# A change to a kernel

A Trainium2 kernel in Tile. Each change is traced through the code before it is run; then its result is given, and at the end why.

## The inputs

From the reference program:

~~~python
D_MODEL = 1024
BATCH = 1
SEQ = 256
DEPTH = 2
N_HEADS = 16
HEAD_DIM = D_MODEL // N_HEADS
D_FF = 4 * D_MODEL
N_A_LAYERS = DEPTH // 2
N_B_LAYERS = DEPTH - N_A_LAYERS
MOBA_BLOCK = 256
MOBA_TOPK = 3
MOBA_Q_CHUNK = 16
FOX_Q_BLOCK = 128
RMS_EPS = 1e-6
NEG_INF = -1e30
DEPTH_2 = 1
EXPAND = 2
D_MIX = EXPAND * D_MODEL
D_SSD = D_MIX // 2
D_MLA = D_MIX - D_SSD
SSD_HEAD_DIM = 64
SSD_HEADS = D_SSD // SSD_HEAD_DIM
SSD_GROUPS = 2
SSD_HPG = SSD_HEADS // SSD_GROUPS
SSD_STATE = 128
CONV_WIDTH = 4
CHUNK = 128
MLA_HEADS = 8
QK_NOPE = 64
QK_ROPE = 32
QK_DIM = QK_NOPE + QK_ROPE
V_HEAD = D_MLA // MLA_HEADS
Q_LORA = 384
KV_LORA = 256
ROPE_THETA = 10000.0
Q_BLOCK = 128
D_FF_2 = 2816
N_MOD = 9
EPS = 1e-6
D_CONV = D_SSD + 2 * SSD_GROUPS * SSD_STATE
IN_WIDTHS = (D_SSD, D_SSD, SSD_GROUPS * SSD_STATE, SSD_GROUPS * SSD_STATE,
             SSD_HEADS, Q_LORA, KV_LORA, QK_ROPE)
D_IN_PROJ = sum(IN_WIDTHS)
IN_SPLITS = tuple(int(v) for v in np.cumsum(IN_WIDTHS)[:-1])
def setup_inputs(seed=0):
    out = dict(first_inputs(seed))
    for name, value in second_inputs(seed + 1).items():
        if name != "x":
            out[name + "_2"] = value
    return out
def setup_inputs(seed=0):
    import zlib
    import numpy as np
    out = dict(_drawn_inputs(seed))
    spreads = {}
    factors = {'attn_norm': 8.0,
     'kv_norm': 8.0,
     'mlp_norm': 3.275,
     'final_norm': 2.708,
     'conv_b_2': 7.442,
     'd_skip_2': 7.442,
     'ssd_norm_w_2': 3.302,
     'q_norm_w_2': 8.0,
     'kv_norm_w_2': 3.142,
     'mla_norm_w_2': 3.257,
     'norm_ffn2_2': 3.438}
    for name, (base, spread) in spreads.items():
        noise = np.random.default_rng([zlib.crc32(name.encode()), seed]).standard_normal(out[name].shape)
        drawn = base * np.exp(spread * noise) if base else spread * noise
        out[name] = __import__('jax').numpy.asarray(drawn.astype(out[name].dtype))
    for name, factor in factors.items():
        out[name] = (out[name] * factor).astype(out[name].dtype)
    return out
~~~

## The kernel

This version passes the check below. Parts that the changes do not touch are left out, as marked.

~~~python
import math
from contextlib import ExitStack
import concourse.bass as bass
import concourse.tile as tile
from concourse import mybir
from concourse._compat import with_exitstack
from concourse.bass_isa import ReduceOp
F32 = mybir.dt.float32
F32R = mybir.dt.float32r
I32 = mybir.dt.int32
AF = mybir.ActivationFunctionType
OP = mybir.AluOpType
AX = mybir.AxisListType
S = 256
D = 1024
H = 16
NEG = -1e30
EPS = 1e-6
TP = 128
F2 = 2816
D_CONV = 1536
INV_FREQ = [10000.0 ** (-i / 16.0) for i in range(16)]
@with_exitstack
def kernel_body(ctx: ExitStack, tc: tile.TileContext, a: dict, out: bass.AP):
    nc = tc.nc
    PE, ACT, DVE, POOL = nc.tensor, nc.scalar, nc.vector, nc.gpsimd
    def pool(name, bufs, **kw):
        return ctx.enter_context(tc.tile_pool(name=name, bufs=bufs, **kw))
    WB, RB = 5, 5
    const = pool("const", 1)
# ... lines 31 to 37 stand in the diff
    trp = pool("trp", 4)
    cbp = pool("cbp", 3)
    dram = pool("dram", 1, space=bass.MemoryType.DRAM)
    psa = pool("psa", 4, space=bass.MemoryType.PSUM)
    psm = pool("psm", 4, space=bass.MemoryType.PSUM)
    ctx.enter_context(tc.manual_schedule())
    def acc_ps(shape=(TP, 512)):
        return psa.tile(list(shape), F32, tag="acc", name="acc")
    def mm_ps(shape=(TP, 512)):
        return psm.tile(list(shape), F32, tag="mm", name="mm")
# ... lines 48 to 55 stand in the diff
        return ap.bitcast(F32)
    def tok(t):
        return slice(t * TP, (t + 1) * TP)
    def cols(s):
        return slice(s * 512, (s + 1) * 512)
    sides = []
    def start(gen):
        s = [gen, 1]
        sides.append(s)
        return s
    def advance(s):
        try:
            s[1] = next(s[0]) or 1
        except StopIteration:
            sides.remove(s)
    def tick():
        for s in list(sides):
            s[1] -= 1
            if s[1] <= 0:
                advance(s)
    def finish(*some):
        while any(s in sides for s in some):
# ... lines 78 to 83 stand in the diff
    ada_order = [(None, j, half, kk) for j in range(9) for half in range(2) for kk in range(4)]
    mixed = {"rate": 0.0, "due": 0.0}
    def slab(w, r0, nk, c0, n, gain=None, m=None):
        m = m or max(1, 1024 // n)
        got = []
        for k in range(0, nk, m):
            j = min(m, nk - k)
            plan.append((w, r0 + k * TP, j, c0, n, None if gain is None else gain[k:k + j]))
            got.append(len(plan) - 1)
            mixed["due"] += mixed["rate"]
            if mixed["due"] >= 1 and ada_order:
                mixed["due"] -= 1
                plan.append(ada_order.pop(0))
        return got
    def load_ahead(most=RB):
        while at["dma"] < min(len(plan), at["prep"] + most):
            e = plan[at["dma"]]
            if e[0] is None:
                j, half, kk = e[1:]
                raw = rawp.tile([TP, 2, 512], F32, tag="raw", name="raw")
                src = a["w_ada_2"][0, kk * 256:(kk + 1) * 256, j * D + half * 512:j * D + half * 512 + 512]
# ... lines 105 to 111 left out
    def prepare():
        i = at["prep"]
        raw, e = ready.pop(i), plan[i]
        at["prep"] += 1
        if e[0] is None:
# ... lines 117 to 121 left out
        if gain is None:
            ACT.copy(hi, raw)
            DVE.tensor_tensor(lo, raw, f(hi), op=OP.subtract)
        else:
            for k in range(m):
                ACT.mul(hi[:, k], raw[:, k], gain[k])
                DVE.scalar_tensor_tensor(out=lo[:, k], in0=raw[:, k], scalar=gain[k], in1=f(hi[:, k]),
                                         op0=OP.mult, op1=OP.subtract)
        ready[i] = [(hi[:, k], lo[:, k]) for k in range(m)]
        at["live"] += 1
    def take(i):
        load_ahead()
        more = 1
        while at["prep"] < len(plan) and (at["prep"] <= i or (more and at["live"] < WB)):
            if at["prep"] > i and plan[at["prep"]][0] is not None:
# ... lines 137 to 140 left out
    def done(i):
        ready.pop(i)
        at["live"] -= 1
    def by_t(xT, t):
        return [(x[0][:, j, tok(t)], x[1][:, j, tok(t)]) for x in xT for j in range(4)]
    def part(p, xs, ws, first, last):
        for n, ((xh, xl), (wh, wl)) in enumerate(zip(xs, ws)):
            PE.matmul(p, lhsT=xh, rhs=wh, start=first and n == 0, stop=False)
            PE.matmul(p, lhsT=xh, rhs=wl, start=False, stop=False)
            PE.matmul(p, lhsT=xl, rhs=wh, start=False, stop=last and n == len(ws) - 1)
    def by_token(idx, xs, ps, first=True, last=True, token_first=False, after=None, before=None):
# ... lines 152 to 154 left out
        for n, t in order:
            if before is not None:
# ... lines 157 to 161 left out
            if after is not None and n == len(idx) - 1:
                after(t)
            tick()
    def by_feature(idx, xT, ps, before=None):
        k = 0
        for i in idx:
            if before is not None:
                before(k)
            for wh, wl in take(i):
                xh, xl = (z[:, k % 4, :] for z in xT[k // 4])
                for n in range(2 * len(ps)):
                    c = slice(n * TP, (n + 1) * TP)
                    o = ps[n // 2][:, n % 2, :]
                    PE.matmul(o, lhsT=wh[:, c], rhs=xh, start=k == 0 and n % 2 == 0, stop=False)
                    PE.matmul(o, lhsT=wh[:, c], rhs=xl, start=False, stop=False)
                    PE.matmul(o, lhsT=wl[:, c], rhs=xh, start=False, stop=k == 7 and n % 2 == 1)
# ... lines 178 to 182 left out
    def pair(tag, shape=(TP, 512)):
        return sb(tag, shape, F32R, tag + "h"), sb(tag, shape, F32R, tag + "l")
    def split(hi, lo, src):
        ACT.copy(hi, src)
        DVE.tensor_tensor(lo, src, f(hi), op=OP.subtract)
    def transposed_into(hi, lo, blocks):
        p = mm_ps((TP, len(blocks), TP))
        for j, b in enumerate(blocks):
            PE.transpose(p[:, j, :], b, ident)
# ... lines 192 to 198 left out
    def new_xT():
        return [pair("x", (TP, 4, S)) for _ in range(2)]
    def into_xT(xT, t, s, bl):
# ... lines 202 to 204 left out
        transposed_into(hi[:, :, tok(t)], lo[:, :, tok(t)], bl)
    def hidden_part(q):
        hi, lo = pair("m", (TP, 2, S))
# ... lines 208 to 212 left out
        junk = sb("ra", name="junk")
# ... lines 214 to 228 left out
        POOL.tensor_tensor(y, v, minus_half, op=OP.pow)
# ... lines 230 to 232 left out
    def row_bc(src, n, dst, queue=None):
        (queue or nc.gpsimd).dma_start(dst, src.unsqueeze(0).to_broadcast([TP, n]))
        return dst
# ... lines 236 to 238 left out
        DVE.tensor_scalar(q, e, 2.0, None, op0=OP.add)
        DVE.reciprocal(q, q)
        DVE.tensor_tensor(z, e, q, op=OP.mult)
        DVE.tensor_tensor(q, z, z, op=OP.mult)
# ... lines 243 to 246 left out
        DVE.scalar_tensor_tensor(out=r, in0=r, scalar=1.0, in1=z, op0=OP.add, op1=OP.mult)
        DVE.tensor_scalar(r, r, 2.0, None, op0=OP.mult)
        return r
    ident = const.tile([TP, TP], F32)
    POOL.memset(ident, 0.0)
    POOL.affine_select(out=ident, in_=ident, pattern=[[-1, TP]], compare_op=OP.not_equal,
                       fill=1.0, base=0, channel_multiplier=1)
    minus_half = const.tile([TP, 1], F32)
    POOL.memset(minus_half, -0.5)
    h = [res.tile([TP, D], F32, name=f"h{t}") for t in range(2)]
    def columns(n, parts, queue):
        rows = sb("ra", (TP, TP), name="rows")
        r = 0
        for src in parts:
            m = src.shape[0]
            queue.dma_start(rows[r:r + m, :], src)
            r += m
        c = const.tile([TP, n], F32, name=f"cols{n}")
        p = mm_ps((TP, n))
        PE.transpose(p, rows[0:n, :], ident[0:n, 0:n])
# ... lines 267 to 271 left out
    for t in range(2):
        nc.sync.dma_start(h[t][:, cols(0)], a["x"][0, tok(t), cols(0)])
    g_attn = [col_list(cols0, 0, 8), col_list(cols0, 8, 8)]
    cols1 = const.tile([TP, 24], F32)
    cols2 = const.tile([TP, 89], F32)
# ... lines 277 to 288 left out
    def plan_hidden(ups, w_down, cuts, rate):
        up, down = [], []
        for j in range(len(cuts) + 1):
            mixed["rate"] = rate if 0 < j < len(cuts) - 1 else 0.0
            if j < len(cuts):
                c0, n = cuts[j]
                up.append([slab(w, 0, 8, c0, n, g, m=2 if n == 512 else 4) for w, g in ups])
            if j > 0:
                c0, n = cuts[j - 1]
                down.append([slab(w_down, c0, n // TP, s * 512, 512) for s in range(2)])
        mixed.update(rate=0.0, due=0.0)
        return up, down
    MLP_CUTS = [(j * 512, 512) for j in range(8)]
# ... lines 302 to 304 left out
    A0 = plan_attention([(wq, n * D, g_attn[0]) for n in range(3)], a["w_o"][0])
    M0 = plan_hidden([(a["w_up"][0], g_mlp[0])], a["w_down"][0], MLP_CUTS, 0.5)
    A1 = plan_attention([(a["fox_w_q"][0], 0, g_attn[1]), (a["w_kv"], 0, g_kv), (a["w_kv"], D, g_kv)], a["w_o"][1])
# ... lines 308 to 310 left out
    X = {"dt": slab(w_in, 0, 8, 2560, 400), "ckv": slab(w_in, 0, 8, 2960, 288, m=2),
         "bc": slab(w_in, 0, 8, D + 1024, 512)}
    for hf in range(2):
        X["uq", hf] = slab(a["w_uq_2"][0], 0, 3, hf * 384, 384, col_list(cols2, 60, 3))
        for q in range(2):
            X["ukv", hf, q] = slab(a["w_ukv_2"][0], 0, 2, hf * 768 + q * 384, 384, col_list(cols2, 63, 2))
    for g in range(2):
        X["xs", g] = slab(w_in, 0, 8, D + g * 512, 512)
    for g in range(2):
        X["z", g] = slab(w_in, 0, 8, g * 512, 512)
    for n, (r0, c) in enumerate(((D, 73), (D + 512, 77), (0, 65), (512, 69))):
        for s in range(2):
            X["out", n, s] = slab(w_out, r0, 4, s * 512, 512, col_list(cols2, c, 4))
# ... lines 324 to 326 left out
    for t in range(2):
        nc.sync.dma_start(h[t][:, cols(1)], a["x"][0, tok(t), cols(1)])
    load_ahead()
    ones = const.tile([TP, TP], F32)
    POOL.memset(ones, 1.0)
    upper = const.tile([TP, TP], F32)
    POOL.affine_select(out=upper, in_=ones, pattern=[[1, TP]], compare_op=OP.is_ge,
                       fill=0.0, base=0, channel_multiplier=-1)
    after = const.tile([TP, TP], F32)
    POOL.affine_select(out=after, in_=ones, pattern=[[-1, TP]], compare_op=OP.is_gt,
                       fill=0.0, base=0, channel_multiplier=1)
    dist = const.tile([TP, S], F32)
    POOL.iota(dist, pattern=[[-1, S]], base=TP, channel_multiplier=1, allow_small_or_imprecise_dtypes=True)
    POOL.affine_select(out=dist, in_=dist, pattern=[[-1, S]], compare_op=OP.is_ge, fill=1e32,
                       base=TP, channel_multiplier=1)
    mask = const.tile([TP, S], F32)
    POOL.memset(mask, 0.0)
    POOL.affine_select(out=mask, in_=mask, pattern=[[-1, S]], compare_op=OP.is_ge, fill=NEG,
                       base=TP, channel_multiplier=1)
    ada = {}
    def ada_begin(n):
        acc = adap.tile([TP, 512], F32, tag="ada", name="ada")
        for q in range(2):
            i = 2 * n + q
            POOL.tensor_scalar(acc[:, q * 256:(q + 1) * 256], b_ada, ident[:, i:i + 1], None, op0=OP.mult)
        return acc
    def ada_step(raw, j, half, kk):
        n = 2 * j + half
        if kk == 0:
            if half == 0:
                ada[j] = dram.tile([1, D], F32, name=f"mod{j}")
            ada["acc"] = ada.pop("next", None) or ada_begin(n)
        acc = ada["acc"]
        for i in range(2):
            k = 2 * kk + i
            DVE.scalar_tensor_tensor(out=acc, in0=raw[:, i, :], scalar=c_act[:, k:k + 1], in1=acc,
                                     op0=OP.mult, op1=OP.add)
        if kk == 2 and n < 17:
            ada["next"] = ada_begin(n + 1)
        if kk == 3:
            POOL.partition_all_reduce(acc, acc, TP, ReduceOp.add)
            row = acc[0:1, :]
            if j in (2, 8):
                POOL.tensor_scalar(row, row, 0.5, None, op0=OP.mult)
            nc.gpsimd.dma_start(ada[j][:, cols(half)], row)
    norm2 = [a["norm_ffn1_2"][0], a["norm_mix_2"][0], a["norm_ffn2_2"][0]]
    def modulation(j):
# ... lines 374 to 388 stand in the diff
                t, nh = halves_[s - 1][:2]
                pr, sm = ex.pop(s - 1)
                p = mm_ps((TP, nh * (t + 1), TP))
                for i in range(nh):
                    for kb in range(t + 1):
                        PE.transpose(p[:, i * (t + 1) + kb, :], pr[:, i, kb * TP:(kb + 1) * TP], ident)
                o = sb("pT", (TP, nh * (t + 1), TP))
                ACT.copy(o, p)
                rs = tt((TP, nh), "rs")
# ... lines 398 to 418 stand in the diff
                give(waiting.pop(0), halves_, pT, values, put)
            yield 1
    def give(i, halves_, pT, values, put):
        t, nh = halves_[i][:2]
        o_T, rs = pT.pop(i)
        vs = values(i)
        n = vs[0][0].shape[1]
        o = mm_ps((TP, nh, n))
        for j in range(nh):
            for kb in range(t + 1):
                PE.matmul(o[:, j, :], lhsT=o_T[:, j * (t + 1) + kb, :], rhs=vs[j][kb], start=kb == 0, stop=kb == t)
        put(i, o, rs)
    HALVES = [(0, 4, 0, 0), (0, 4, 0, 1), (1, 2, 0, 0), (1, 2, 0, 1), (1, 2, 4, 0), (1, 2, 4, 1)]
    def heads_attention(g, q, k, v, bias, mixT):
        mix = [None, None]
        def head(i, j):
            return HALVES[i][2] + HALVES[i][3] + 2 * j
        def scores(i):
            t, nh, h0, half = HALVES[i]
            got = [mm_ps((TP, nh, (t + 1) * TP)) for _ in range(2)]
            for j in range(nh):
                blk, b = divmod(h0 // 2 + j, 2)
# ... lines 441 to 447 stand in the diff
            if bias is None:
                d = dist if t == 1 else dist[:, TP:S]
                for j in range(nh):
                    slope = 2.0 ** (-8.0 * (8 * g + head(i, j) + 1) / H)
# ... lines 452 to 461 stand in the diff
        def put(i, o, rs):
            t, nh, h0, e = HALVES[i]
            if mix[t] is None:
                mix[t] = sb("rb", (TP, 8, 64), name="mix")
            DVE.tensor_tensor(mix[t][:, h0 + e:h0 + 2 * nh:2, :], o, rs.unsqueeze(2).to_broadcast([TP, nh, 64]),
                              op=OP.mult)
        def run():
            yield from attention(HALVES, scores, biased, values, put, lambda: len(v) == 2, 3 if g == 0 else 2)
            for t in range(2):
                mixT[t] += transposed(blocks(mix[t].rearrange("p a b -> p (a b)")), "m")
                yield 1
        return run()
    def attention_layer(layer, ids, xT, vs, chains, next_chain):
        rstd, rrow = [], []
        def before(t, k):
            finish(chains[t][k // 4])
        def roots():
            for t in range(2):
                rstd.append(rsqrt(vs[t][0]))
            yield 1
            ys = []
            for t in range(2):
                y = sb("ra", (TP, TP), name="rstdb")
                DVE.tensor_copy(y, rstd[t].to_broadcast([TP, TP]))
                ys.append(y)
            yield 1
            p = mm_ps((TP, S))
            for t in range(2):
                PE.transpose(p[:, tok(t)], ys[t], ident)
            r = sb("rr", (TP, S), name="rrow")
            ACT.copy(r, p)
            rrow.append(r)
        def values(g, v):
            ps = [acc_ps() for _ in range(2)]
            rt = []
            def before0(t, k):
                if g == 0:
# ... lines 499 to 504 stand in the diff
                for u in (range(2) if g == 0 else (t,)):
                    if g == 0 and u == 0:
                        finish(*rt)
                    o = sb("q", name="vtok")
                    ACT.mul(o, ps[u], rstd[u])
                    v.append(o)
            by_token(ids["v", g], lambda t: by_t(xT, t), ps, before=before0, after=evacuate)
        def queries(n, g):
            ps = [acc_ps((TP, 2, S)) for _ in range(2)]
            by_feature(ids[n, g], xT, ps)
            got = []
            for p in ps:
                o = sb("q", (TP, 2, S), name=n + "T")
                DVE.tensor_tensor(o, p, rrow[0].unsqueeze(1).to_broadcast([TP, 2, S]), op=OP.mult)
                got.append(o)
# ... lines 520 to 537 stand in the diff
        acc = [[acc_ps() for _ in range(2)] for _ in range(2)]
        for s in range(2):
            by_token(ids["o", 0, s], lambda t: mixT[0][t], [acc[t][s] for t in range(2)], last=False)
        finish(chain1)
        def update(t, s):
            DVE.tensor_tensor(h[t][:, cols(s)], acc[t][s], h[t][:, cols(s)], op=OP.add)
            next_chain(t, s)
        token_first([ids["o", 1, s] for s in range(2)], lambda t: mixT[1][t], acc, False, update, True)
    def token_first(ids, xs, acc, first, update, by_half=False):
        for t, s in ((0, 0), (1, 0), (0, 1), (1, 1)) if by_half else ((0, 0), (0, 1), (1, 0), (1, 1)):
            n = 0
            for i in ids[s]:
# ... lines 550 to 554 left out
                if i == ids[s][-1]:
                    update(t, s)
                tick()
    def raw_chain(xT, ss, vs):
        chains = [[None, None], [None, None]]
        def chain(t, s):
            if s == 0:
                ss[t] = tt((TP, 2), "ss")
            square_sum(ss[t], s, h[t][:, cols(s)], D)
            yield 2
            into_xT(xT, t, s, blocks(h[t][:, cols(s)]))
            if s == 1:
                vs[t].append(total(ss[t], 2, EPS))
# ... lines 568 to 571 left out
        xT, vs = [], [[], []]
        chains, go = raw_chain(xT, [None, None], vs)
        return xT, vs, chains, go
    def hidden(plans, cuts, up, update, by_half=False):
# ... lines 576 to 578 left out
        for j in range(len(cuts) + 1):
# ... lines 580 to 585 left out
            elif j == len(cuts):
                token_first(downs[j - 1], by_block(made), acc, False, lambda t, s: update(t, s, acc[t][s]),
                            by_half)
            made = new
    def mlp(layer, plans, xT, vs, chains, next_chain, between=lambda j: None, by_half=True):
        r2 = [None, None]
        def up(j, ids):
            between(j)
            ps = [mm_ps((TP, 2, S)) for _ in range(2)]
            def before(k):
                if j == 0:
                    finish(chains[0][k // 4], chains[1][k // 4])
            by_feature(ids[0], xT, ps, before)
            if j == 0:
                for t in range(2):
                    r2[t] = tt((TP, 1), "r2")
                    DVE.reciprocal(r2[t], vs[t][0])
            hT = []
            for p in ps:
                r = sb("ra", (TP, 2, S), name="relu")
                ACT.activation(out=r, in_=p, func=AF.Relu)
                q = sb("rb", (TP, 2, S), name="sq")
                DVE.tensor_tensor(q, r, p, op=OP.mult)
                hT += hidden_part(q)
            return hT
        def update(t, s, p):
            DVE.scalar_tensor_tensor(out=h[t][:, cols(s)], in0=p, scalar=r2[t], in1=h[t][:, cols(s)],
                                     op0=OP.mult, op1=OP.add)
# ... lines 614 to 619 stand in the diff
            PE.matmul(p, lhsT=wf[0][:, k], rhs=xh, start=k == 0, stop=False)
            PE.matmul(p, lhsT=wf[0][:, k], rhs=xl, start=False, stop=False)
            PE.matmul(p, lhsT=wf[1][:, k], rhs=xh, start=False, stop=k == 7)
        fT = sb("ra", (H, S), name="fT")
        ACT.copy(fT, p)
        yield 1
        p = mm_ps((TP, 2, H))
        y = tt((TP, 2, H), "fy")
        for t in range(2):
            PE.transpose(p[:, t, :], fT[:, tok(t)], ident[0:H, 0:H])
        for t in range(2):
            DVE.scalar_tensor_tensor(out=y[:, t, :], in0=p[:, t, :], scalar=rstd[t], in1=bf_bc,
                                     op0=OP.mult, op1=OP.add)
        e = tt((TP, 2, H), "fe")
        DVE.scalar_tensor_tensor(out=e, in0=y, scalar=-1.0, in1=y, op0=OP.mult, op1=OP.min)
        ACT.activation(out=e, in_=e, func=AF.Exp)
        yield 1
# ... lines 637 to 681 stand in the diff
    b_ada = const.tile([TP, 256], F32)
    sin = const.tile([TP, 2, 16], F32)
    cos = const.tile([TP, 2, 16], F32)
    wf = [const.tile([TP, 8, H], F32R, name=n) for n in ("wfh", "wfl")]
    def fill_columns(c, parts):
        rows = sb("rb", (TP, TP), name="rows")
        r = 0
        for src in parts:
# ... lines 690 to 699 stand in the diff
        nc.gpsimd.dma_start(b_ada[0:36, :], a["b_ada_2"].rearrange("o (k p) -> (o k) p", p=256))
        by_row = [a["conv_w_2"][0].rearrange("w (k p) -> (w k) p", p=TP)] + \
            [a[n][0].rearrange("(k p) -> k p", p=TP)
             for n in ("conv_b_2", "q_norm_w_2", "kv_norm_w_2", "ssd_norm_w_2", "mla_norm_w_2", "c_2")]
        yield from fill_columns(cols1, [a["mlp_norm"].rearrange("l (k p) -> (l k) p", p=TP),
                                        a["kv_norm"].rearrange("(k p) -> k p", p=TP)])
        raw = sb("rb", (TP, 8, H), name="wf")
        nc.gpsimd.dma_start(raw, a["w_f"].rearrange("(k p) f -> p k f", p=TP))
        for n, t in (("b_f", bf_bc), ("dt_bias_2", dtb_bc), ("a_log_2", a_bc), ("d_skip_2", ds_bc)):
            row_bc(a[n] if n == "b_f" else a[n][0], H, t)
        pos_i = tt((TP, 2), "pos_i", I32)
        nc.gpsimd.dma_start(pos_i, a["positions_2"].rearrange("o (t p) -> p (o t)", p=TP))
        POOL.tensor_tensor(raw, raw, cols1[:, 16:24].unsqueeze(2).to_broadcast([TP, 8, H]), op=OP.mult)
        POOL.tensor_copy(wf[0], raw)
        POOL.tensor_tensor(wf[1], raw, f(wf[0]), op=OP.subtract)
        yield from fill_columns(cols2, by_row)
        POOL.tensor_scalar(cols2[:, 0:60], cols2[:, 0:60], 0.5, None, op0=OP.mult)
        pos = tt((TP, 2), "pos")
        POOL.tensor_copy(pos, pos_i)
        freq = tt((TP, 16), "freq")
        for i in range(16):
            POOL.memset(freq[:, i:i + 1], INV_FREQ[i])
        ang = tt((TP, 2, 16), "ang")
        turns = tt((TP, 2, 16), "turns")
        DVE.tensor_tensor(ang, pos.unsqueeze(2).to_broadcast([TP, 2, 16]),
                          freq.unsqueeze(1).to_broadcast([TP, 2, 16]), op=OP.mult)
        DVE.tensor_scalar(turns, ang, 1.0 / (2 * math.pi), 12582912.0, op0=OP.mult, op1=OP.add)
        DVE.tensor_scalar(turns, turns, 12582912.0, None, op0=OP.subtract)
        p1, p2 = 6.28125, 2029.0 / 2 ** 20
        for c in (p1, p2, 2 * math.pi - p1 - p2):
            DVE.scalar_tensor_tensor(out=ang, in0=turns, scalar=-c, in1=ang, op0=OP.mult, op1=OP.add)
# ... lines 731 to 734 left out
        DVE.scalar_tensor_tensor(out=ang, in0=ang, scalar=-1.0, in1=ang, op0=OP.mult, op1=OP.max)
        DVE.tensor_scalar(ang, ang, -1.0, math.pi / 2, op0=OP.mult, op1=OP.add)
        ACT.activation(out=cos, in_=ang, func=AF.Sin)
        ACT.activation(out=a_bc, in_=a_bc, func=AF.Exp)
    def modulated(xT, t, src, r, shift, gain):
        ys = []
        for s in range(2):
            y = sb("rb", name="hn")
            DVE.scalar_tensor_tensor(out=y, in0=src[s], scalar=r, in1=gain[:, cols(s)], op0=OP.mult, op1=OP.mult)
            ys.append(y)
        for s in range(2):
            DVE.tensor_tensor(ys[s], ys[s], shift[:, cols(s)], op=OP.add)
# ... lines 747 to 749 left out
    def add_gated(acc, t, s, gate):
        y = sb("ra", name="gated")
        DVE.tensor_tensor(y, acc, gate[:, cols(s)], op=OP.mult)
        DVE.tensor_tensor(h[t][:, cols(s)], h[t][:, cols(s)], y, op=OP.add)
    def norm_chain(shift, gain):
        xT, ss, chains = [], [None, None], [None, None]
        def rest(t):
# ... lines 757 to 759 left out
            yield from modulated(xT, t, halves(h[t]), r, shift, gain)
        def go(t, s):
            if s == 0:
                ss[t] = tt((TP, 2), "ss")
            square_sum(ss[t], s, h[t][:, cols(s)], D)
# ... lines 765 to 767 left out
    def two_norms_chain(fin, shift, gain):
        xT, ss, su, u, chains = [], [None, None], [None, None], [[], []], [None, None]
        def rest(t):
            yield 1
            v, w = total(ss[t], 2, EPS), total(su[t], 2, 0.0)
            DVE.scalar_tensor_tensor(out=w, in0=v, scalar=EPS, in1=w, op0=OP.mult, op1=OP.add)
            rr, r = rsqrt(w), rsqrt(v)
            yield 1
            yield from modulated(xT, t, u[t], rr, shift, gain)
            for s in range(2):
                DVE.tensor_scalar(h[t][:, cols(s)], u[t][s], r, None, op0=OP.mult)
        def go(t, s):
            if s == 0:
                ss[t], su[t] = tt((TP, 2), "ss"), tt((TP, 2), "su")
            y = sb("rb", name="u")
            DVE.tensor_tensor(y, h[t][:, cols(s)], fin[:, cols(s)], op=OP.mult)
            square_sum(ss[t], s, h[t][:, cols(s)], D)
            square_sum(su[t], s, y, D)
            u[t].append(y)
# ... lines 787 to 789 left out
    def ffn(plans, xT, chains, gate, next_chain, between):
        pending = []
        def first_up(ids):
            parts = [pair("m", (TP, 2, S)) for _ in range(2)]
            sg = []
            def gates(t):
                x = sb("ra", name="sg")
                ACT.activation(out=x, in_=ps[t], func=AF.Silu)
                sg.append(x)
            def chain(t, q):
                yield 1
                for i, (hi, lo) in enumerate(parts):
                    transposed_into(hi[:, :, tok(t)], lo[:, :, tok(t)], blocks(q)[2 * i:2 * i + 2])
            def products(t):
                q = sb("rb", name="gu")
                DVE.tensor_tensor(q, sg[t], ps[t], op=OP.mult)
                pending.append(start(chain(t, q)))
            ps = [mm_ps() for _ in range(2)]
            by_token(ids[0], lambda t: by_t(xT, t), ps, token_first=True,
                     before=lambda t, k: finish(chains[t]), after=gates)
            ps = [mm_ps() for _ in range(2)]
            by_token(ids[1], lambda t: by_t(xT, t), ps, token_first=True, after=products)
            return [(hi[:, j, :], lo[:, j, :]) for hi, lo in parts for j in range(2)]
        def up(j, ids):
# ... lines 814 to 817 left out
            ps = [mm_ps((TP, 2, S)) for _ in range(n // S)]
            by_feature(ids[0], xT, ps)
            sg = []
            for p in ps:
                x = sb("ra", (TP, 2, S), name="sg")
# ... lines 823 to 829 left out
                q = sb("rb", (TP, 2, S), name="gu")
# ... lines 831 to 833 left out
        def update(t, s, p):
            add_gated(p, t, s, gate() if callable(gate) else gate)
            next_chain(t, s)
# ... lines 837 to 852 left out
    def mixer(xT, chains, gate, next_chain, between):
# ... lines 854 to 886 left out
            x = sb("rb", (TP, 384), name="cq")
# ... lines 888 to 892 left out
            x = sb("rb", (TP, 288), name="ckv")
# ... lines 894 to 913 left out
                th = sb("ra", (TP, 2, S), name="th")
# ... lines 915 to 917 left out
        cT = sb("m", (TP, 2, S), name="cT")
# ... lines 919 to 922 left out
            xf = [sb("rb", (TP, 2, S), name="xf") for _ in range(2)]
# ... lines 924 to 952 left out
                x = sb("rb", (TP, 4, 96), name="qtok")
# ... lines 954 to 956 left out
            ktok = [sb("rb", (TP, 4, 96), name="ktok") for _ in range(2)]
# ... lines 958 to 968 left out
        halves_ = [(0, 4, 0), (0, 4, 4)] + [(1, 2, g) for g in range(0, 8, 2)]
        ym = [big(name="ym") for _ in range(2)]
        ymT, yT = [[], []], [[], []]
        def scores(i):
            t, nh, g = halves_[i]
            p = mm_ps((TP, nh, (t + 1) * TP))
            for j in range(nh):
                hf, hd = divmod(g + j, 4)
                for kb in range(t + 1):
                    PE.matmul(p[:, j, tok(kb)], lhsT=qT[t][hf][0:96, hd, :], rhs=kT[kb][hf][0:96, hd, :],
                              start=True, stop=True)
            return {i: p}
        def biased(i, pr, sc):
            t, nh, g = halves_[i]
            mk = (mask[:, TP:S] if t == 0 else mask).unsqueeze(1).to_broadcast([TP, nh, (t + 1) * TP])
            DVE.tensor_tensor(pr, sc, mk, op=OP.add)
            return 1.0 / math.sqrt(96.0)
        def values(i):
            t, nh, g = halves_[i]
            return [[v[kb][(g + j) // 4][:, (g + j) % 4, :] for kb in range(t + 1)] for j in range(nh)]
        def put(i, o, rs):
            t, nh, g = halves_[i]
# ... lines 991 to 1009 left out
        ps = [acc_ps((TP, 2, S)) for _ in range(2)]
        finish(*heads)
        mla = start(latent_attention())
        by_feature(X["xs", 0], xT, ps)
        in0 = start(inputs(0, ps))
        ps = [acc_ps((TP, 2, S)) for _ in range(2)]
        by_feature(X["xs", 1], xT, ps)
        finish(in0, conv_bc)
        def ssd(g):
            hs = slice(8 * g, 8 * g + 8)
            p = mm_ps((TP, TP))
            PE.transpose(p, bT[:, g, 0:TP], ident)
            bt = cbp.tile([TP, TP], F32, tag="cb", name="bt")
            ACT.copy(bt, p)
            xd = sb("rb", name="xdd")
            POOL.tensor_tensor(by_head(xd), by_head(xdt[0][g]), decay[:, hs].unsqueeze(2).to_broadcast([TP, 8, 64]),
                               op=OP.mult)
            cb = []
            for t in range(2):
                p = mm_ps((TP, TP))
                PE.matmul(p, lhsT=bT[:, g, tok(t)], rhs=cT[:, g, tok(t)], start=True, stop=True)
                x = cbp.tile([TP, TP], F32, tag="cb", name="cb")
                DVE.tensor_tensor(x, p, upper, op=OP.mult)
                cb.append(x)
# ... lines 1034 to 1036 left out
            for s in range(len(units) + 2):
                if s < len(units):
                    t, b = units[s]
                    h0 = 8 * g + 4 * b
                    m = sb("gm", (TP, 4, TP))
                    POOL.tensor_tensor(m, after.unsqueeze(1).to_broadcast([TP, 4, TP]),
                                       dA[:, t, h0:h0 + 4].unsqueeze(2).to_broadcast([TP, 4, TP]), op=OP.mult)
                    ms[s] = m
                if s >= 2:
                    t, b = units[s - 2]
                    m, y = ms.pop(s - 2), xs_tok[t][g]
                    p = mm_ps((TP, 256))
                    for i in range(4):
                        c0 = (4 * b + i) * 64
                        PE.matmul(p[:, i * 64:(i + 1) * 64], lhsT=m[:, i, :], rhs=xdt[t][g][:, c0:c0 + 64],
                                  start=True, stop=True)
                    DVE.tensor_tensor(y[:, b * 256:(b + 1) * 256], y[:, b * 256:(b + 1) * 256], p, op=OP.add)
                if 1 <= s <= len(units):
                    t, b = units[s - 1]
                    m = ms[s - 1]
                    p = mm_ps((TP, 4, TP))
                    for i in range(4):
                        PE.matmul(p[:, i, :], lhsT=m[:, i, :], rhs=upper, start=True, stop=True)
                    ACT.activation(out=m, in_=p, func=AF.Exp)
                    DVE.tensor_tensor(m, m, cb[t].unsqueeze(1).to_broadcast([TP, 4, TP]), op=OP.mult)
                if s == 1:
                    p = mm_ps()
                    PE.matmul(p, lhsT=bt, rhs=xd, start=True, stop=True)
                    prev = sb("rb", name="prev")
                    ACT.copy(prev, p)
                if s == 3:
                    p = mm_ps()
                    PE.matmul(p, lhsT=cT[:, g, tok(1)], rhs=prev, start=True, stop=True)
                    yo = sb("ra", (TP, 8, 64), name="yo")
                    DVE.tensor_tensor(yo, by_head(p), ea[:, hs].unsqueeze(2).to_broadcast([TP, 8, 64]), op=OP.mult)
                    y = xs_tok[1][g]
                    DVE.tensor_tensor(y, y, yo.rearrange("p h d -> p (h d)"), op=OP.add)
                yield 2
        def gated(g, sz):
# ... lines 1076 to 1078 left out
            ss = [tt((TP, 2), "ss") for _ in range(2)]
# ... lines 1080 to 1091 left out
        def state_space(g, sz):
            yield from ssd(g)
            while len(sz) < 2:
                yield 1
            yield from gated(g, sz)
# ... lines 1097 to 1100 left out
        finish(mla)
        for g in range(2):
            psz = [acc_ps() for _ in range(2)]
            def z_out(t):
                th = sb("ra", name="th")
                ACT.activation(out=th, in_=psz[t], func=AF.Tanh, scale=0.5)
                y = sb("pT", name="sz")
                DVE.scalar_tensor_tensor(out=y, in0=th, scalar=1.0, in1=psz[t], op0=OP.add, op1=OP.mult)
                sz[g].append(y)
            by_token(X["z", g], xs, psz, after=z_out)
            if g == 0:
                finish(in1)
# ... lines 1113 to 1115 left out
        for n in range(3):
            if n == 2:
                finish(ssd0)
            src = ymT if n < 2 else yT
            for s in range(2):
                by_token(X["out", n, s], lambda t: src[t][4 * (n % 2):4 * (n % 2) + 4], [acc[t][s] for t in range(2)],
                         first=n == 0, last=False)
        finish(ssd1)
        def update(t, s):
            add_gated(acc[t][s], t, s, gate)
            next_chain(t, s)
        token_first([X["out", 3, s] for s in range(2)], lambda t: yT[t][4:8], acc, False, update)
    keep = const
    xT, vs, chains, go = residual_chain()
    for t in range(2):
        for s in range(2):
            go(t, s)
    start(setup())
# ... lines 1134 to 1140 stand in the diff
    mods, late = {}, {}
    def ahead1(j):
        if j == 3:
            mods.update((i, modulation(i)) for i in range(3))
            fin = row_bc(a["final_norm"], D, big(name="fin"))
            late["ffn1"] = two_norms_chain(fin, mods[0], mods[1])
    mlp(1, M1, cur[0], cur[1], cur[2], lambda t, s: late["ffn1"][2](t, s), ahead1, False)
    def ahead2(j):
        if j == 3:
            mods.update((i, modulation(i)) for i in range(3, 6))
            late["mix"] = norm_chain(mods[3], mods[4])
    ffn(F1, late["ffn1"][0], late["ffn1"][1], mods[2], lambda t, s: late["mix"][2](t, s), ahead2)
    def ahead3():
        mods.update((i, modulation(i)) for i in range(6, 8))
        late["ffn2"] = norm_chain(mods[6], mods[7])
    mixer(late["mix"][0], late["mix"][1], mods[5], lambda t, s: late["ffn2"][2](t, s), ahead3)
    def ahead4(j):
        if j == 1:
            mods[8] = modulation(8)
            late["fin"] = row_bc(a["norm_final_2"], D, big(name="fin"))
    ss = [None, None]
    def last(t):
        yield 1
        r = rsqrt(total(ss[t], 2, EPS))
        for s in range(2):
            y = sb("rb", name="y")
            DVE.scalar_tensor_tensor(out=y, in0=h[t][:, cols(s)], scalar=r, in1=late["fin"][:, cols(s)],
                                     op0=OP.mult, op1=OP.mult)
            nc.sync.dma_start(out[0, tok(t), cols(s)], y)
    def go_last(t, s):
        if s == 0:
            ss[t] = tt((TP, 2), "ss")
        square_sum(ss[t], s, h[t][:, cols(s)], D)
# ... lines 1174 to 1176 left out
    finish(*sides)
# ... lines 1178 to 1183 left out
_OUTS = [((1, 256, 1024), 'float32')]
def kernel(**inputs):
# ... lines 1186 to 1188 left out
    from concourse import mybir as _mybir
    from concourse.bass_utils import run_bass_kernel_spmd as _run
    nc = _bacc.Bacc("TRN2", target_bir_lowering=False, num_devices=1)
    arrays, args = {}, {}
    for name in _INS:
        a = _np.ascontiguousarray(inputs[name])
        arrays[f"in_{name}_dram"] = a
        args[name] = nc.dram_tensor(f"in_{name}_dram", a.shape, _mybir.dt.from_np(a.dtype), kind="ExternalInput").ap()
    outs = []
    for i, (shape, dtype) in enumerate(_OUTS):
        dt = _mybir.dt.from_np(_np.dtype(dtype))
        outs.append(nc.dram_tensor(f"out_{i}_dram", shape, dt, kind="ExternalOutput").ap())
# ... lines 1201 to 1203 left out
    got = tuple(r.results[0][f"out_{i}_dram"] for i in range(len(_OUTS)))
    return got[0]
~~~

## The check

Each version is built for the chip and then run in the instruction-level simulator with its race detector on. The run must end, and the outputs must be finite and agree with the reference within bounds. A version can fail by a data race, a semaphore race, a deadlock, NaN or inf, wrong values, a read of memory that it has not written, or a refusal by the build. The simulator fills memory that was never written with NaN and refuses most reads of bytes that still belong to an earlier tile. Tile gives a tile its slot at its first write; tiles of one tag take their slots in the order in which the code first writes them, while other ready work may be reordered; a deadlock over slots is found when the kernel is built.

## Change 1, to the kernel above

~~~diff
--- before.py
+++ after.py
@@ -31,7 +31,7 @@
     rawp = pool("rawp", RB)
     whp = pool("whp", WB)
     res = pool("res", 1)
-    b4 = pool("b4", 6)
+    b4 = pool("b4", 5)
     s2 = pool("s2", 3)
     adap = pool("adap", 2)
     tiny = pool("tiny", 18)
@@ -48,8 +48,8 @@
     BUFS = {"x": 4, "q": 12, "m": 10, "ra": 3, "rb": 6, "pr": 3, "pT": 4, "gm": 3, "rr": 1}
     def sb(tag, shape=(TP, 512), dt=F32, name=None):
         return s2.tile(list(shape), dt, tag=tag, name=name or tag, bufs=BUFS[tag])
-    def big(shape=(TP, D), name="b"):
-        return b4.tile(list(shape), F32, tag="b", name=name)
+    def big(shape=(TP, D), name="b", dt=F32):
+        return b4.tile(list(shape), dt, tag="b", name=name)
     def tt(shape, name="t", dt=F32):
         return tiny.tile(list(shape), dt, tag="t", name=name)
     def f(ap):
@@ -78,6 +78,9 @@
             for s in some:
                 if s in sides:
                     advance(s)
+    def after_all(*some):
+        while any(s in sides for s in some):
+            yield 1
     plan = []
     ready = {}
     at = {"dma": 0, "prep": 0, "live": 0}
@@ -374,15 +377,31 @@
         m = big(name="mod")
         nc.gpsimd.dma_start(m, ada[j].to_broadcast([TP, D]))
         if j % 3 == 1:
-            g = row_bc(norm2[j // 3], D, big(name="gn"))
             POOL.tensor_scalar(m, m, 1.0, None, op0=OP.add)
-            POOL.tensor_tensor(m, m, g, op=OP.mult)
+            for s in range(2):
+                g = row_bc(norm2[j // 3][cols(s)], 512, sb("rb", name="gn"))
+                POOL.tensor_tensor(m[:, cols(s)], m[:, cols(s)], g, op=OP.mult)
         return m
     def attention(halves_, scores, biased, values, put, ready_v=lambda: True, spacing=2):
         sc, ex, pT = {}, {}, {}
         waiting = []
         n = len(halves_)
         for s in range(n + 1):
+            if s < n:
+                if s not in sc:
+                    sc.update(scores(s))
+                t, nh = halves_[s][:2]
+                pr = sb("pr", (TP, nh, (t + 1) * TP))
+                scale = biased(s, pr, sc.pop(s))
+                m = tt((TP, nh), "m")
+                DVE.tensor_reduce(out=m, in_=pr, axis=AX.X, op=OP.max, negate=True)
+                if scale != 1.0:
+                    DVE.tensor_scalar(m, m, scale, None, op0=OP.mult)
+                sm = tt((TP, nh), "sm")
+                for i in range(nh):
+                    ACT.activation(out=pr[:, i, :], in_=pr[:, i, :], func=AF.Exp, bias=m[:, i:i + 1], scale=scale,
+                                   accum_out=sm[:, i:i + 1])
+                ex[s] = pr, sm
             if waiting and ready_v():
                 give(waiting.pop(0), halves_, pT, values, put)
             if s >= 1:
@@ -398,21 +417,6 @@
                 DVE.reciprocal(rs, sm)
                 pT[s - 1] = o, rs
                 waiting.append(s - 1)
-            if s < n:
-                if s not in sc:
-                    sc.update(scores(s))
-                t, nh = halves_[s][:2]
-                pr = sb("pr", (TP, nh, (t + 1) * TP))
-                scale = biased(s, pr, sc.pop(s))
-                m = tt((TP, nh), "m")
-                DVE.tensor_reduce(out=m, in_=pr, axis=AX.X, op=OP.max, negate=True)
-                if scale != 1.0:
-                    DVE.tensor_scalar(m, m, scale, None, op0=OP.mult)
-                sm = tt((TP, nh), "sm")
-                for i in range(nh):
-                    ACT.activation(out=pr[:, i, :], in_=pr[:, i, :], func=AF.Exp, bias=m[:, i:i + 1], scale=scale,
-                                   accum_out=sm[:, i:i + 1])
-                ex[s] = pr, sm
             yield spacing
         while waiting:
             if ready_v():
@@ -441,7 +445,11 @@
                 for e in range(2):
                     r = slice(64 * e, 64 * e + 64)
                     PE.matmul(got[e][:, j, :], lhsT=q[blk][r, b, tok(t)], rhs=k[blk][r, b, 0:(t + 1) * TP],
-                              start=True, stop=True)
+                              start=True, stop=bias is None)
+                if bias is not None:
+                    for e in range(2):
+                        PE.matmul(got[e][:, j, :], lhsT=bias["of"][g][64 * e:64 * e + 48, h0 + e + 2 * j, :],
+                                  rhs=bias["key"][64 * e:64 * e + 48, 0:(t + 1) * TP], start=False, stop=True)
             return {i: got[0], i + 1: got[1]}
         def biased(i, pr, sc):
             t, nh = HALVES[i][:2]
@@ -452,10 +460,12 @@
                     DVE.scalar_tensor_tensor(out=pr[:, j, :], in0=d, scalar=-8.0 * slope, in1=sc[:, j, :],
                                              op0=OP.mult, op1=OP.add)
                 return 0.125
-            h0, e = HALVES[i][2:]
-            b = bias[0][g][:, e:8:2, :] if t == 0 else bias[1][2 * g + h0 // 4][:, e:4:2, :]
-            DVE.scalar_tensor_tensor(out=pr, in0=sc, scalar=0.125, in1=b, op0=OP.mult, op1=OP.add)
-            return 1.0
+            mk = mask[:, TP:S] if t == 0 else mask
+            for j in range(nh):
+                hd = 8 * g + head(i, j)
+                DVE.scalar_tensor_tensor(out=pr[:, j, :], in0=sc[:, j, :], scalar=bias["query"][:, t, hd:hd + 1], in1=mk,
+                                         op0=OP.add, op1=OP.add)
+            return 0.125
         def values(i):
             t, nh = HALVES[i][:2]
             return [[v[kb][:, head(i, j) * 64:(head(i, j) + 1) * 64] for kb in range(t + 1)] for j in range(nh)]
@@ -499,6 +509,8 @@
                     before(t, k)
                     if t == 1 and k == 4:
                         rt.append(start(roots()))
+                        if layer == 1:
+                            start_bias()
             def evacuate(t):
                 if g == 0 and t == 0:
                     return
@@ -520,18 +532,16 @@
             return got
         mixT = [[[], []], [[], []]]
         v = [[], []]
+        bias, fb = None, []
+        if layer == 1:
+            bias = {"of": head_of}
+        def start_bias():
+            fb.append(start(forget_bias(xT, rstd, bias)))
         values(0, v[0])
-        bias, fb = None, None
-        if layer == 1:
-            bias = [[], []]
-            fb = start(forget_bias(xT, rstd, bias))
         q, k = queries("q", 0), queries("k", 0)
-        if fb is not None:
-            finish(fb)
+        finish(*fb)
         chain0 = start(heads_attention(0, q, k, v[0], bias, mixT[0]))
         q, k = queries("q", 1), queries("k", 1)
-        if bias is not None:
-            finish(bias[2])
         chain1 = start(heads_attention(1, q, k, v[1], bias, mixT[1]))
         values(1, v[1])
         finish(chain0)
@@ -614,6 +624,7 @@
             next_chain(t, s)
         hidden(plans, MLP_CUTS, up, update, by_half)
     def forget_bias(xT, rstd, bias):
+        yield 2
         p = mm_ps((H, S))
         for k in range(8):
             xh, xl = (z[:, k % 4, :] for z in xT[k // 4])
@@ -637,45 +648,25 @@
         l1 = log1p_of(e, (TP, 2, H))
         lf = tt((TP, 2, H), "lf")
         DVE.scalar_tensor_tensor(out=lf, in0=y, scalar=0.0, in1=l1, op0=OP.min, op1=OP.subtract)
-        yield 2
+        lf8 = sb("ra", (TP, 2, TP), name="lf8")
+        POOL.memset(lf8, 0.0)
+        for i in range(0, TP, 32):
+            DVE.tensor_scalar(lf8[:, :, i:i + H], lf, -8.0, None, op0=OP.mult)
+        yield 3
         p = mm_ps((TP, 2, H))
+        pT = mm_ps((TP, S))
         for t in range(2):
             PE.matmul(p[:, t, :], lhsT=upper, rhs=lf[:, t, :], start=True, stop=t == 0)
+            PE.matmul(pT[:, tok(t)], lhsT=lf8[:, t, :], rhs=upper, start=True, stop=t == 0)
             if t == 1:
                 PE.matmul(p[:, t, :], lhsT=ones, rhs=lf[:, 0, :], start=False, stop=True)
-        c = const.tile([TP, 2, H], F32, name="c")
-        DVE.tensor_copy(c, p)
-        yield 1
-        p = mm_ps((H, S))
-        for t in range(2):
-            PE.transpose(p[:, tok(t)], c[:, t, :], ident)
-        cT = sb("ra", (H, S), name="cT")
-        ACT.mul(cT, p, -1.0)
-        cd = dram.tile([H, S], F32, name="cd")
-        nc.gpsimd.dma_start(cd, cT)
-        x1s = []
-        for r in range(0, H, 4):
-            x1 = big((TP, 4, S), "fb1")
-            nc.gpsimd.dma_start(x1, cd[r:r + 4, :].unsqueeze(0).to_broadcast([TP, 4, S]))
-            x1s.append(x1)
-        yield 4
-        def build(g):
-            x0 = big((TP, 8, TP), "fb0")
-            bias[0].append(x0)
-            bias[1].extend(x1s[2 * g:2 * g + 2])
-            for q in range(2):
-                x1 = x1s[2 * g + q]
-                r = 8 * g + 4 * q
-                for i in range(4):
-                    DVE.scalar_tensor_tensor(out=x0[:, 4 * q + i, :], in0=x1[:, i, 0:TP],
-                                             scalar=c[:, 0, r + i:r + i + 1], in1=mask[:, TP:S],
-                                             op0=OP.add, op1=OP.add)
-                    DVE.scalar_tensor_tensor(out=x1[:, i, :], in0=x1[:, i, :], scalar=c[:, 1, r + i:r + i + 1],
-                                             in1=mask, op0=OP.add, op1=OP.add)
-                    if i % 2:
-                        yield 1
-        yield from build(0)
-        bias.append(start(build(1)))
+                PE.matmul(pT[:, tok(t)], lhsT=lf8[:, 0, :], rhs=ones, start=False, stop=True)
+        bias["query"] = c = const.tile([TP, 2, H], F32, name="c")
+        ACT.mul(c, p, 8.0)
+        bias["key"] = k = const.tile([TP, S], F32R, name="ck")
+        ACT.copy(k, pT)
+        for i in (32, 96):
+            DVE.tensor_tensor(k[i:i + 32], pT[i:i + 32], f(k[i:i + 32]), op=OP.subtract)
     const_tiles = {n: const.tile([TP, H], F32, name=n) for n in ("bf_bc", "dtb_bc", "a_bc", "ds_bc")}
     bf_bc, dtb_bc, a_bc, ds_bc = const_tiles.values()
     c_act = const.tile([TP, 8], F32)
@@ -690,10 +681,20 @@
             m = src.shape[0]
             nc.gpsimd.dma_start(rows[r:r + m, :], src)
             r += m
-        yield 4
+        yield 12
         p = mm_ps((TP, r))
         PE.transpose(p, rows[0:r, :], ident[0:r, 0:r])
         DVE.tensor_copy(c, p)
+    head_of = []
+    def heads_of():
+        e = tt((TP, H), "e")
+        POOL.tensor_tensor(e, ident[:, 0:H], ident[:, 32:32 + H], op=OP.add)
+        for i in (64, 96):
+            POOL.tensor_tensor(e, e, ident[:, i:i + H], op=OP.add)
+        for g in range(2):
+            x = big((TP, 8, TP), "of", F32R)
+            POOL.tensor_copy(x, e[:, 8 * g:8 * g + 8].unsqueeze(2).to_broadcast([TP, 8, TP]))
+            head_of.append(x)
     def setup():
         yield 16
         POOL.memset(b_ada, 0.0)
@@ -1134,7 +1135,7 @@
     nxt = residual_chain()
     attention_layer(0, A0, xT, vs, chains, nxt[3])
     cur, nxt = nxt, residual_chain()
-    mlp(0, M0, cur[0], cur[1], cur[2], nxt[3])
+    mlp(0, M0, cur[0], cur[1], cur[2], nxt[3], lambda j: heads_of() if j == 5 else None)
     cur, nxt = nxt, residual_chain()
     attention_layer(1, A1, cur[0], cur[1], cur[2], nxt[3])
     cur = nxt
~~~

### Trace

1. Inventory by hunk.
 - `b4` drops from 6 to 5 slots of 4 KiB, and `big` gains `dt`.
 - `after_all` is a new generator.
 - `modulation` loads the norm gain in two 512-column halves from tag "rb" instead of one "b" tile.
 - `attention` moves the scores/exp block ahead of the give and transpose blocks. Tags touched: "pr", "t", "pT", PSUM "mm".
 - `scores` adds a second matmul per head with `start=False`; `biased` adds a per-partition scalar and the mask.
 - `start_bias` is called from `before0`; the finishes change.
 - `forget_bias` drops the DRAM round trip and its six big tiles, and adds `lf8` ("ra"), a second PSUM tile, and the const tile `ck`.
 - `fill_columns` waits 12 ticks instead of 4.
 - `heads_of` builds two F32R big tiles, called from layer 0's `mlp` at j == 5.

2. Arithmetic of `head_of`. `e` sums `ident[:, 0:H]` and its columns from 32, 64 and 96, so e[p,h] is 1 when p mod 32 equals h, for h below 16. The tile for g is e[:, 8g:8g+8] broadcast over 128 columns. With e=1, rows 64 to 111 hold a selector at 64+h, zeros at 80 to 95, and a selector at 96+h. Any scratch row outside these is multiplied by zero, provided it is finite.

3. Arithmetic of `ck`. `lf8` is zeroed over all 256 columns, then columns i to i+15 for i = 0, 32, 64, 96 get -8·lf. For t=0, `lhsT=lf8[:, 0, :], rhs=upper` gives prefix sums at n >= p. For t=1 the same, plus `lhsT=lf8[:, 0, :], rhs=ones`, the total of the first 128 tokens. So pT[m, n] is -8c of head m mod 32, and zero in rows 16 to 31. `ACT.copy(k, pT)` writes the rounded part to all 128 rows. The loop over 32 and 96 replaces those quadrants with pT minus the rounded part. Rows 0 to 47 and 64 to 111 therefore carry high plus low, and every row is written.

4. Sum in the softmax. PSUM holds qk - 8c_key. `biased` adds `bias["query"][:, t, hd:hd+1]`, which is 8c, and the mask, and returns 0.125, the scale that the exp and the negated max both use. That equals the old 0.125·qk + c_q - c_k. The masked cells are near -1e30 and exp to 0. The split leaves roughly fp32-level error on a key bias of maybe a thousand, which is small after the 0.125. Index check: `h0 + e + 2*j` equals `head(i, j)`; for (1, 2, 4, 1), j=1 it is 7, inside 8 columns.

5. Does a later `start=True` destroy an open group in the same bank? The Trainium skill's PSUM page says a first matmul clears the bits of its whole bank over the written quadrants. In `scores`, for j=0 both e matmuls start, then both bias matmuls add, and only then does j=1 start. got[0] and got[1] are separate tiles, so e=1's start does not touch e=0's bank. Head 0's data is complete when j=1 clears bits, and data is not cleared. In `forget_bias`, p and pT are separate tiles, and t=0's slices are complete before t=1's starts. No partial sum is lost.

6. Operand rules. The new matmul reads partitions 64e to 64e+47, starting at 0 or 64, matching the q/k row position, so each bank sees one row tile only. Both operands are F32R, produced by rounding writes: `POOL.tensor_copy`, `ACT.copy` and the `DVE.tensor_tensor` subtraction. GpSimd touches no PSUM: `lf8` and `e` are SBUF, and pT is read by ACT and DVE. `k[i:i + 32]` and `pT[i:i + 32]` start at a quadrant. `biased` has one PSUM tensor input, and `mk` is SBUF.

7. Does anything read names or bytes too early? `start_bias` is defined before `values(0, v[0])`, and `bias` is the dict by then. At t=1, k=4 roots is started first, then forget. Tick 1: roots writes rstd, forget yields 2. Tick 3: forget reads xT, whose chains `before` has finished. Tick 4 reads rstd. `finish(*fb)` precedes `chain0`, so "query" and "key" exist. In layer 0 `fb` is empty and `finish()` returns. `head_of` is filled at j=5 of layer 0's `mlp`, whose eight cuts include 5.

8. Is the wait of 12 too long, so that `prepare` reads unwritten `cols1`? Setup first advances at tick 1, issues rows at 17, and writes `cols1` at 29 and `cols2` at 41. Layer 0's attention has per-call ticks: values 8 and 8, output 8 and 8, queries 4 times at least 4. That gives 48 or more. The first M0 slab can be prepared only with at most 5 live slabs, so around tick 40 at the lowest reading. `cols1` is there by 29. The ada steps need `c_act`; its lines are left out, but M0 schedules ada only from j=1. The margin looks adequate, though the tick placement in `by_feature` is not printed.

9. "pr" has 3 slots. A chain now allocates pr(s) before the transposes that release pr(s-1). With chain0 and chain1 together, each rests holding at most one; a step brings the count to at most 3, then releases. Three suffice where any free slot is taken. If slots were rotated strictly, chain0 at spacing 3 with two chain1 steps between would ask for its own slot; Tile allocates from a free pool, so this closes on that. `latent_attention` on its own needs two.

10. PSUM "mm", 4 banks: a chain rests holding at most one unread score tile. On an even step it holds none and takes 2, with the other's 1 making 3. Then p and o are taken after a score tile is read. `give`'s o is read by `put` at once. Nothing asks for a fifth that is released later in program order.

11. "b" with 5 slots. Layer 1 attention holds the two "of" tiles. Then mods 0, 1, 2 and fin make four once the "of" tiles are read. mods 2 to 5 make four, and in the mixer mods[5], two `ym`, mods 6 and 7 make at most five, as far as the printed users show. mods[8] and the last fin come after mods[5] and `ym` are done. The six big tiles removed from `forget_bias` had needed the sixth.

12. "rb" and "ra". `gn` is written by DMA and read by the next Pool instruction, so it never rests live. `rows` now rests 12 ticks next to up to four `mix` tiles, five of six. `lf8` is emitted after the two `rstdb` tiles have been transposed and `fT` read or nearly so; three slots suffice on the printed users. `log1p_of`'s tags are partly left out. Space falls by 4 KiB for b4 and rises by 1 KiB for `ck`.

13. Weighing. No certain fault turned up. The riskiest new access is the `start=False` bias matmul into the score bank, closed by the loop that issues it for each j before the next `start=True`. Remaining doubt lies in slot counts ("pr" at 3, "b" at 5) and setup timing in lines not printed; a deadlock would be the likeliest failure. The forecast is a pass.

Verdict before the run: it passes the check (chance of passing: 80 in 100).

### Result

The version passed the check.

## Why change 1 passed

A near version failed with a data race:

~~~text
PsumBankConflict: PSUM bank conflict (core 0): PE WRITE(mm_4006) and the earlier PE WRITE(mm_4006) both use PSUM bank 7, partitions 0-31, and nothing orders them: the earlier instruction is PE instruction #2213 and engine PE is only synchronized with PE instructions through #2193. PSUM collision: two Tensor Engine matmuls from different row tiles (stationary operands at SBUF partitions 64 and 0, tiling mode 64x128) write the same PSUM bank quadrant (partitions 0-127 and 0-127) without ordering. The PE array runs different row tiles of one tiling mode concurrently; on trn2 this is NRT error 1004 (PSUM_COLLISION) at 4 or more fp32 columns per matmul and silently wrong sums at 1-2 columns.
[cut]
~~~

From that version to this one:

~~~diff
--- before.py
+++ after.py
@@ -449,6 +449,6 @@
                 if bias is not None:
                     for e in range(2):
-                        PE.matmul(got[e][:, j, :], lhsT=bias["of"][g][0:48, h0 + e + 2 * j, :],
-                                  rhs=bias["key"][:, 0:(t + 1) * TP], start=False, stop=True)
+                        PE.matmul(got[e][:, j, :], lhsT=bias["of"][g][64 * e:64 * e + 48, h0 + e + 2 * j, :],
+                                  rhs=bias["key"][64 * e:64 * e + 48, 0:(t + 1) * TP], start=False, stop=True)
             return {i: got[0], i + 1: got[1]}
         def biased(i, pr, sc):
@@ -649,11 +649,11 @@
         lf = tt((TP, 2, H), "lf")
         DVE.scalar_tensor_tensor(out=lf, in0=y, scalar=0.0, in1=l1, op0=OP.min, op1=OP.subtract)
-        lf8 = sb("ra", (TP, 2, 48), name="lf8")
+        lf8 = sb("ra", (TP, 2, TP), name="lf8")
         POOL.memset(lf8, 0.0)
-        for i in (0, 32):
+        for i in range(0, TP, 32):
             DVE.tensor_scalar(lf8[:, :, i:i + H], lf, -8.0, None, op0=OP.mult)
         yield 3
         p = mm_ps((TP, 2, H))
-        pT = mm_ps((48, S))
+        pT = mm_ps((TP, S))
         for t in range(2):
             PE.matmul(p[:, t, :], lhsT=upper, rhs=lf[:, t, :], start=True, stop=t == 0)
@@ -664,7 +664,8 @@
         bias["query"] = c = const.tile([TP, 2, H], F32, name="c")
         ACT.mul(c, p, 8.0)
-        bias["key"] = k = const.tile([48, S], F32R, name="ck")
+        bias["key"] = k = const.tile([TP, S], F32R, name="ck")
         ACT.copy(k, pT)
-        DVE.tensor_tensor(k[32:48], pT[32:48], f(k[32:48]), op=OP.subtract)
+        for i in (32, 96):
+            DVE.tensor_tensor(k[i:i + 32], pT[i:i + 32], f(k[i:i + 32]), op=OP.subtract)
     const_tiles = {n: const.tile([TP, H], F32, name=n) for n in ("bf_bc", "dtb_bc", "a_bc", "ds_bc")}
     bf_bc, dtb_bc, a_bc, ds_bc = const_tiles.values()
@@ -689,7 +690,9 @@
         e = tt((TP, H), "e")
         POOL.tensor_tensor(e, ident[:, 0:H], ident[:, 32:32 + H], op=OP.add)
+        for i in (64, 96):
+            POOL.tensor_tensor(e, e, ident[:, i:i + H], op=OP.add)
         for g in range(2):
             x = big((TP, 8, TP), "of", F32R)
-            POOL.tensor_copy(x[0:48], e[0:48, 8 * g:8 * g + 8].unsqueeze(2).to_broadcast([48, 8, TP]))
+            POOL.tensor_copy(x, e[:, 8 * g:8 * g + 8].unsqueeze(2).to_broadcast([TP, 8, TP]))
             head_of.append(x)
     def setup():
~~~

The easiest place to break was the second matmul per head in `scores`. It adds into the bank that the q/k matmul has just written, and for e=1 that matmul reads `q[blk][r, b, tok(t)]` from partition 64.

In the near version the bias matmul used `lhsT=bias["of"][g][0:48, ...]` for both values of e. Row tiles 64 and 0 then wrote one PSUM tile with nothing ordering them. The message states this: "stationary operands at SBUF partitions 64 and 0", bank 7. It names only `mm_4006`, so `got[1]` is the likely tile.

This version slices `64 * e:64 * e + 48` in both operands. Each bank is therefore written from one row tile only: `got[0]` from partition 0 and `got[1]` from 64. The rule is in the Trainium skill's PSUM page (different row tiles may not access one bank at the same time) and in the message.

The slice needs valid data in rows 64 to 111. `lf8` repeats the heads at 0, 32, 64 and 96. `ck` has 128 rows, with residuals written for `(32, 96)`. `e` gains the identity columns from 64 and 96. High and low parts and their selectors therefore exist in both halves.

The trace in hindsight. Step 6 decided it: "each bank sees one row tile only". It states the fact in one clause without the collision rule, and step 13 rightly picks the same bias matmul as the riskiest access but closes it only by the order of the `start=True` flags, while the near run broke on its row tile. Steps 2 and 3 correctly supply the duplicated rows. 

The pass settles, for this build and simulator, the doubts on "pr" at 3 slots, "b" at 5 and the setup delay of 12. Step 8 rested on tick placement in left-out lines, and steps 11 and 12 on users only partly printed. Step 9 rested on free-pool allocation. Nothing here was run on a chip.

To carry over. When a matmul is added to accumulate into a bank already written from another start partition, check that its operands start in the same row tile, and that the rows moved there hold the needed data.
